# Start-up loading of the first activations and first weight group: uneven DMA pieces, x staged in the pair buffers, per-block dependency keys, a reordered matmul sequence and a shorter PE warm-up

A Trainium2 kernel in Tile, reviewed for correctness before it was run.

## The reference

~~~python
import jax, jax.numpy as jnp
from jax import lax
import numpy as np
D_MODEL = 2048
BATCH = 1
SEQ = 256
DEPTH = 2
D_CONV = 512
D_HGRN = 768
D_RET = 768
D_MIX = D_CONV + D_HGRN + D_RET
CONV_WIDTH = 31
HGRN_HEAD_DIM = 128
HGRN_HEADS = D_HGRN // HGRN_HEAD_DIM
RET_HEAD_DIM = 128
RET_HEADS = D_RET // RET_HEAD_DIM
CHUNK = 64
D_FF = 4 * D_MODEL
ROPE_BASE = 10000.0
LN_EPS = 1e-5
DEEPNORM_ALPHA = (2.0 * DEPTH) ** 0.25
DEEPNORM_BETA = (8.0 * DEPTH) ** -0.25
SPLITS = (D_CONV, D_CONV,
          D_HGRN, D_HGRN, D_HGRN, D_HGRN,
          D_RET, D_RET, D_RET, D_RET)
D_IN = sum(SPLITS)
kernel_name = 'hybrid_conv_hgrn2_retention_block'
def layer_norm(x, g, b):
    xf = x.astype(jnp.float32)
    mu = jnp.mean(xf, axis=-1, keepdims=True)
    var = jnp.mean(jnp.square(xf - mu), axis=-1, keepdims=True)
    return (xf - mu) * lax.rsqrt(var + LN_EPS) * g + b
def rope(x, positions):
    half = x.shape[-1] // 2
    inv = ROPE_BASE ** (-jnp.arange(half, dtype=jnp.float32) / half)
    ang = positions.astype(jnp.float32)[..., None] * inv
    cos = jnp.cos(ang)[:, :, None, :]
    sin = jnp.sin(ang)[:, :, None, :]
    x1, x2 = x[..., :half], x[..., half:]
    return jnp.concatenate([x1 * cos - x2 * sin, x1 * sin + x2 * cos], axis=-1)
def to_chunks(x):
    b, t, h, d = x.shape
    return x.reshape(b, t // CHUNK, CHUNK, h, d).transpose(1, 0, 3, 2, 4)
def from_chunks(x):
    n, b, h, c, d = x.shape
    return x.transpose(1, 0, 3, 2, 4).reshape(b, n * c, h, d)
def conv_mixer(a_in, gate_in, w_dw, b_dw, ln_g, ln_b):
    u = a_in.astype(jnp.float32) * jax.nn.sigmoid(gate_in.astype(jnp.float32))
    y = lax.conv_general_dilated(u, w_dw.astype(jnp.float32)[:, None, :], window_strides=(1,),
                                 padding=[(CONV_WIDTH - 1, 0)],
                                 dimension_numbers=('NWC', 'WIO', 'NWC'),
                                 feature_group_count=D_CONV) + b_dw
    return jax.nn.silu(layer_norm(y, ln_g, ln_b))
def hgrn2_mixer(q_in, f_in, i_in, g_in, lb, norm_g):
    b, t, _ = q_in.shape
    shp = (b, t, HGRN_HEADS, HGRN_HEAD_DIM)
    q = jax.nn.silu(q_in.astype(jnp.float32)).reshape(shp)
    inp = i_in.astype(jnp.float32).reshape(shp)
    lb = lb.astype(jnp.float32)
    log_sig = jax.nn.log_sigmoid(f_in.astype(jnp.float32))
    pos_lb = lb > 0
    log_lb = jnp.log(jnp.where(pos_lb, lb, 1.0))
    log_f = jnp.where(pos_lb, jnp.logaddexp(log_lb, jnp.log1p(-lb) + log_sig), log_sig)
    k = (-jnp.expm1(log_f)).reshape(shp)
    log_f = log_f.reshape(shp)
    causal = jnp.tril(jnp.ones((CHUNK, CHUNK), dtype=bool))[:, :, None]
    def step(S, xs):
        qc, kc, ic, lfc = xs
        cum = jnp.cumsum(lfc, axis=2)
        rel = cum[:, :, :, None, :] - cum[:, :, None, :, :]
        decay = jnp.where(causal, jnp.exp(jnp.where(causal, rel, 0.0)), 0.0)
        scores = jnp.einsum('bhtd,bhsd,bhtsd->bhts', qc, kc, decay)
        o = (jnp.einsum('bhts,bhse->bhte', scores, ic)
             + jnp.einsum('bhtd,bhde->bhte', qc * jnp.exp(cum), S))
        last = cum[:, :, -1:, :]
        S = (jnp.exp(last[:, :, 0, :])[..., None] * S
             + jnp.einsum('bhsd,bhse->bhde', kc * jnp.exp(last - cum), ic))
        return S, o
    S0 = jnp.zeros((b, HGRN_HEADS, HGRN_HEAD_DIM, HGRN_HEAD_DIM), jnp.float32)
    _, o = lax.scan(step, S0, (to_chunks(q), to_chunks(k), to_chunks(inp), to_chunks(log_f)))
    o = from_chunks(o)
    o = o * lax.rsqrt(jnp.mean(jnp.square(o), axis=-1, keepdims=True) + LN_EPS)
    return o.reshape(b, t, D_HGRN) * norm_g * jax.nn.sigmoid(g_in.astype(jnp.float32))
def retention_mixer(q_in, k_in, v_in, g_in, positions, gn_g, gn_b):
    b, t, _ = q_in.shape
    shp = (b, t, RET_HEADS, RET_HEAD_DIM)
    q = rope(q_in.astype(jnp.float32).reshape(shp), positions)
    k = rope(k_in.astype(jnp.float32).reshape(shp), positions) * RET_HEAD_DIM ** -0.5
    v = v_in.astype(jnp.float32).reshape(shp)
    log_gamma = jnp.log1p(-(2.0 ** (-5.0 - jnp.arange(RET_HEADS, dtype=jnp.float32))))
    idx = jnp.arange(CHUNK, dtype=jnp.float32)
    diff = idx[:, None] - idx[None, :]
    intra = jnp.where(diff >= 0, jnp.exp(log_gamma[:, None, None] * jnp.maximum(diff, 0.0)), 0.0)
    q_decay = jnp.exp(log_gamma[:, None] * (idx + 1.0))
    k_decay = jnp.exp(log_gamma[:, None] * (CHUNK - 1.0 - idx))
    chunk_decay = jnp.exp(log_gamma * CHUNK)
    def step(S, xs):
        qc, kc, vc = xs
        scores = jnp.einsum('bhtd,bhsd->bhts', qc, kc) * intra
        o = (jnp.einsum('bhts,bhse->bhte', scores, vc)
             + jnp.einsum('bhtd,bhde->bhte', qc * q_decay[:, :, None], S))
        S = (chunk_decay[:, None, None] * S
             + jnp.einsum('bhsd,bhse->bhde', kc * k_decay[:, :, None], vc))
        return S, o
    S0 = jnp.zeros((b, RET_HEADS, RET_HEAD_DIM, RET_HEAD_DIM), jnp.float32)
    _, o = lax.scan(step, S0, (to_chunks(q), to_chunks(k), to_chunks(v)))
    o = from_chunks(o)
    mu = jnp.mean(o, axis=-1, keepdims=True)
    var = jnp.mean(jnp.square(o - mu), axis=-1, keepdims=True)
    o = ((o - mu) * lax.rsqrt(var + LN_EPS)).reshape(b, t, D_RET) * gn_g + gn_b
    return jax.nn.silu(g_in.astype(jnp.float32)) * o
def setup_inputs(seed: int = 0) -> dict:
    key = jax.random.key(seed)
    ks = jax.random.split(key, 20)
    f32 = jnp.float32
    def nrm(k, shape, scale):
        return jax.random.normal(k, shape, f32) * scale
    x = nrm(ks[0], (BATCH, SEQ, D_MODEL), 1.0)
    positions = (jnp.arange(SEQ, dtype=jnp.int32)[None, :]
                 + jax.random.randint(ks[1], (BATCH, 1), 0, 1024, dtype=jnp.int32))
    return {
        'x': x,
        'positions': positions,
        'w_in': nrm(ks[2], (DEPTH, D_MODEL, D_IN), D_MODEL ** -0.5),
        'w_dw': nrm(ks[3], (DEPTH, CONV_WIDTH, D_CONV), CONV_WIDTH ** -0.5),
        'b_dw': nrm(ks[4], (DEPTH, D_CONV), 0.02),
        'conv_ln_g': 1.0 + nrm(ks[5], (DEPTH, D_CONV), 0.02),
        'conv_ln_b': nrm(ks[6], (DEPTH, D_CONV), 0.02),
        'hgrn_lb': nrm(ks[7], (DEPTH, D_HGRN), 0.1),
        'hgrn_norm_g': 1.0 + nrm(ks[8], (DEPTH, D_HGRN), 0.02),
        'ret_gn_g': 1.0 + nrm(ks[9], (DEPTH, D_RET), 0.02),
        'ret_gn_b': nrm(ks[10], (DEPTH, D_RET), 0.02),
        'w_out': nrm(ks[11], (DEPTH, D_MIX, D_MODEL), D_MIX ** -0.5 * DEEPNORM_BETA),
        'ln1_g': 1.0 + nrm(ks[12], (DEPTH, D_MODEL), 0.02),
        'ln1_b': nrm(ks[13], (DEPTH, D_MODEL), 0.02),
        'w_ff1': nrm(ks[14], (DEPTH, D_MODEL, D_FF), D_MODEL ** -0.5),
        'w_ff2': nrm(ks[15], (DEPTH, D_FF, D_MODEL), D_FF ** -0.5 * DEEPNORM_BETA),
        'ln2_g': 1.0 + nrm(ks[16], (DEPTH, D_MODEL), 0.02),
        'ln2_b': nrm(ks[17], (DEPTH, D_MODEL), 0.02),
    }
def reference(x, positions, w_in, w_dw, b_dw, conv_ln_g, conv_ln_b, hgrn_lb, hgrn_norm_g,
              ret_gn_g, ret_gn_b, w_out, ln1_g, ln1_b, w_ff1, w_ff2, ln2_g, ln2_b):
    dtype = x.dtype
    lbp = jax.nn.softmax(hgrn_lb.astype(jnp.float32), axis=0)
    lower_bounds = jnp.clip(jnp.cumsum(lbp, axis=0) - lbp[0], 0.0, 1.0 - 1e-6)
    split_idx = np.cumsum(SPLITS)[:-1].tolist()
    for l in range(DEPTH):
        proj = jnp.einsum('btd,de->bte', x, w_in[l])
        ca, cg, hq, hf, hi, hg, rq, rk, rv, rg = jnp.split(proj, split_idx, axis=-1)
        y_conv = conv_mixer(ca, cg, w_dw[l], b_dw[l], conv_ln_g[l], conv_ln_b[l])
        y_hgrn = hgrn2_mixer(hq, hf, hi, hg, lower_bounds[l], hgrn_norm_g[l])
        y_ret = retention_mixer(rq, rk, rv, rg, positions, ret_gn_g[l], ret_gn_b[l])
        mix = jnp.concatenate([y_conv, y_hgrn, y_ret], axis=-1).astype(dtype)
        h = jnp.einsum('bte,ed->btd', mix, w_out[l])
        x = layer_norm(DEEPNORM_ALPHA * x + h, ln1_g[l], ln1_b[l]).astype(dtype)
        f = jnp.square(jax.nn.relu(jnp.einsum('btd,df->btf', x, w_ff1[l])))
        h = jnp.einsum('btf,fd->btd', f, w_ff2[l])
        x = layer_norm(DEEPNORM_ALPHA * x + h, ln2_g[l], ln2_b[l]).astype(dtype)
    return x
_drawn_inputs = setup_inputs
def setup_inputs(seed=0):
    import zlib
    import numpy as np
    out = dict(_drawn_inputs(seed))
    spreads = {}
    factors = {'b_dw': 8.0,
     'conv_ln_g': 21.513,
     'conv_ln_b': 52.583,
     'hgrn_lb': 8.0,
     'hgrn_norm_g': 27.694,
     'ret_gn_g': 24.312,
     'ret_gn_b': 23.852}
    for name, (base, spread) in spreads.items():
        noise = np.random.default_rng([zlib.crc32(name.encode()), seed]).standard_normal(out[name].shape)
        drawn = base * np.exp(spread * noise) if base else spread * noise
        out[name] = __import__('jax').numpy.asarray(drawn.astype(out[name].dtype))
    for name, factor in factors.items():
        out[name] = (out[name] * factor).astype(out[name].dtype)
    return out
~~~

## The kernel before

This version passed the check below.

Parts that the change does not touch are left out, as marked.

~~~python
from contextlib import ExitStack
import numpy as np
import concourse.bass as bass
import concourse.tile as tile
from concourse import mybir
from concourse._compat import with_exitstack
F32 = mybir.dt.float32
F32R = mybir.dt.float32r
BF16 = mybir.dt.bfloat16
I32 = mybir.dt.int32
U8 = mybir.dt.uint8
AF = mybir.ActivationFunctionType
ALU = mybir.AluOpType
P = 128
DEPTH = 2
D = 2048
T = 256
KB = D // P
W = 512
CONVW = 31
EPS = 1e-5
ALPHA = (2.0 * DEPTH) ** 0.25
LEVELS = (1, 2, 4, 8, 16, 32, 64)
NCH = 4
HP = 3
ORDER = [("cg", 0), ("ca", 0), ("hf", 0), ("hq", 0), ("hg", 0), ("cg", 1), ("ca", 1),
         ("hf", 1), ("hq", 1), ("hg", 1), ("hf", 2), ("hq", 2), ("hg", 2),
         ("rq", 0), ("rk", 0), ("rg", 0), ("rq", 1), ("rk", 1), ("rq", 2), ("rk", 2),
         ("rg", 1), ("rg", 2)]
MIXK = ((4, 8), (0, 4), (12, 4))
MT = (2, 0, 1, 3)
LAZY = (3,)
WARM = 11
HEAD, TAIL = 6, 6
PACK = (("ident", P), ("tri", P), ("lbt", 12), ("hng", 12), ("rgg", 12), ("rgb", 12), ("clg", 8), ("clb", 8),
        ("cbd", 8), ("cw", 8 * CONVW), ("inv", 1), ("sgn", 1), ("lng", 3 * KB), ("lnb", 3 * KB),
        ("gk", 12), ("gq", 12), ("gq2", 12))
class Buf:
    def __init__(self, ring=None, t=None):
        self.ring, self.t, self.uses, self.log, self.slot, self.end = ring, t, 0, [], None, 0.0
class Ring:
    def __init__(self, tiles):
        self.free = [(0.0, t) for t in tiles]
    def buf(self):
        return Buf(self)
class Op:
    __slots__ = ("eng", "cost", "fn", "bufs", "deps", "succ", "left", "ready", "slack", "floor", "main", "need",
                 "end", "late", "same")
class Plan:
    CROSS, SAME = 0.22, 0.13
    def __init__(self):
        self.ops, self.last = [], {}
        self.pe_prefix = []
    def op(self, eng, cost, fn, r=(), w=(), slack=8.0, floor=8.0, need=None, after=(), chain=None, late=0.0, same=None):
        o = Op()
        o.eng, o.cost, o.fn, o.slack, o.floor, o.need, o.late = eng, cost, fn, slack, floor, need, late
        o.same = (0.0 if eng == "PE" else self.SAME) if same is None else same
        o.succ, o.ready, o.main, o.end = [], 0.0, None, None
        deps = {}
        bufs = []
        for items, wr in ((r, False), (w, True)):
            for it in items:
                b, part = it if isinstance(it, tuple) else (it, None)
                if b not in bufs:
                    bufs.append(b)
                keep = []
                for (p, pp, pw) in b.log:
                    hit = pp is None or part is None or pp == part
                    if hit and (wr or pw) and p is not o:
                        deps[p] = True
                        if wr and (part is None or pp == part):
                            continue
                    keep.append((p, pp, pw))
                keep.append((o, part, wr))
                b.log = keep
        for p in after:
            if p is not None:
                deps.setdefault(p, True)
        if chain is not None:
            p = self.last.get(chain)
            if p is not None:
                deps.setdefault(p, False)
            self.last[chain] = o
        for b in bufs:
            if b.ring is not None:
                b.uses += 1
        o.bufs = bufs
        o.deps = deps
        o.left = len(deps)
        for p, full in deps.items():
            p.succ.append((o, full))
        self.ops.append(o)
        return o
    def main(self, cost, fn, r, w):
        o = self.op("PE", cost, fn, r, w, chain="PE")
        o.main = len(self.pe_prefix)
        self.pe_prefix.append(cost)
        return o
    def run(self):
        pre = [0.0]
        for c in self.pe_prefix:
            pre.append(pre[-1] + c)
        free, avail, at = {}, {}, 0
        for o in self.ops:
            free.setdefault(o.eng, 0.0)
            avail.setdefault(o.eng, [])
            if o.left == 0:
                avail[o.eng].append(o)
        todo = len(self.ops)
        def start(o):
            t = max(free[o.eng], o.ready)
            for b in o.bufs:
                if b.ring is not None and b.t is None:
                    if not b.ring.free:
                        return None
                    t = max(t, min(f for f, _ in b.ring.free))
            return t
        while todo:
            best = None
            for e, lst in avail.items():
# ... lines 121 to 128 left out
            for o in avail[e]:
                t = start(o)
                if t is None or t > t0 + 0.12:
                    continue
                if o.main is not None:
                    k = 50.0
                elif o.need is not None:
                    k = pre[o.need.main] - pre[at] + free["PE"] - t0 - o.late
                else:
                    k = max(o.slack - (t0 - o.ready), o.floor)
                if pick is None or k < pick[0]:
                    pick = (k, t, o)
            _, t, o = pick
            avail[e].remove(o)
            for b in o.bufs:
                if b.ring is not None and b.t is None:
                    i = min(range(len(b.ring.free)), key=lambda j: b.ring.free[j][0])
                    b.slot = b.ring.free.pop(i)
                    b.t = b.slot[1]
            o.fn()
            o.end = t + o.cost
            free[e] = o.end
            seen = o.end + (2.0 if e == "DMA" else 0.0)
            if o.main is not None:
                at = o.main + 1
            for b in o.bufs:
                if b.ring is not None:
                    b.uses -= 1
                    b.end = max(b.end, seen + self.CROSS)
                    if b.uses == 0:
                        b.ring.free.append((b.end, b.slot[1]))
            for s, full in o.succ:
                if full:
                    s.ready = max(s.ready, seen + (self.CROSS if s.eng != e else s.same))
                s.left -= 1
                if s.left == 0:
                    avail[s.eng].append(s)
            todo -= 1
@with_exitstack
def block_kernel(ctx: ExitStack, tc: tile.TileContext, a: dict, out: bass.AP):
    nc = tc.nc
    V, S, G = nc.vector, nc.scalar, nc.gpsimd
    pool = ctx.enter_context(tc.tile_pool(name="sb", bufs=1))
    psum = ctx.enter_context(tc.tile_pool(name="ps", bufs=1, space=bass.MemoryType.PSUM))
    plan = Plan()
    op = plan.op
    def ring(name, n, shape, dt=F32, p=pool):
        return Ring([p.tile(list(shape), dt, name=f"{name}{i}") for i in range(n)])
    raws = ring("raw", 3, [P, 2048])
    wps = ring("wp", 6, [P, 2, 1024], F32R)
    pairbufs = ring("pair", 2, [P, 4 * W])
    acts = ring("act", 8, [P, 2, 4, T], F32R)
    r2 = ring("r2_", 11, [P, W])
    r1 = ring("r1_", 4, [P, T])
    sm = ring("sm", 6, [P, 64])
    mm = ring("mm", 4, [P, W], F32, psum)
    aux = ring("aux", 4, [P, W], F32, psum)
    def keep(name, shape, dt=F32):
        return Buf(None, pool.tile(list(shape), dt, name=name))
    def act(n, ptr=0, ps=False):
        return 0.000833 * n + (0.051 if ps else 0.093) + 0.093 * ptr
    def dve(n, ptr=0, fast=False):
        return (0.00052 if fast else 0.001042) * n + 0.069 + 0.06 * ptr
    POOLC, POW = 0.26, 1.5
    npack = sum(n for _, n in PACK)
    cst = keep("cst", [P, npack])
    C, o_ = {}, 0
    for name_, n_ in PACK:
        C[name_] = cst.t[:, o_:o_ + n_]
        o_ += n_
    ident, tri = C["ident"], C["tri"]
    hng = C["hng"].rearrange("p (l n) -> p l n", l=2)
    rgg = C["rgg"].rearrange("p (l n) -> p l n", l=2)
    rgb = C["rgb"].rearrange("p (l n) -> p l n", l=2)
    clg = C["clg"].rearrange("p (l n) -> p l n", l=2)
    clb = C["clb"].rearrange("p (l n) -> p l n", l=2)
    cbd = C["cbd"].rearrange("p (l n) -> p l n", l=2)
    cw = C["cw"].rearrange("p (l n j) -> p l n j", l=2, j=CONVW)
    lng = C["lng"].rearrange("p (l n) -> p l n", l=3)
    lnb = C["lnb"].rearrange("p (l n) -> p l n", l=3)
    lbt = C["lbt"].rearrange("p (l n) -> p l n", l=2)
    maskl = keep("maskl", [P, 7, 64], U8)
    x_nat = keep("x_nat", [P, 2, D])
    csc = keep("csc", [P, 2, T])
    u_t = keep("u_t", [P, 4, CONVW - 1 + T])
    lbs = keep("lbs", [P, 12])
    lb1, oml1 = lbs.t[:, 0:6], lbs.t[:, 6:12]
    class Unit:
        pass
    def load2(src, parts=1):
        raw, n = raws.buf(), 2048 // parts
        ops = [op("DMA", 2.92 / parts, lambda f=f: nc.sync.dma_start(
            out=raw.t[:, f * n:(f + 1) * n], in_=src[:, f * n:(f + 1) * n]), w=[(raw, f * n // 1024 if parts == 2
                                                                                else f if parts > 1 else None)],
            chain="dma") for f in range(parts)]
        return raw, ops, parts
    def unit(ld, i, spare=False):
        u = Unit()
        raw, dmas, parts = ld
        u.w, u.parts = (acts.buf() if spare else wps.buf()), max(parts // 2, 1)
        def wt():
            return u.w.t.rearrange("p s b t -> p s (b t)") if spare else u.w.t
        n = 1024 // u.parts
        u.ops = dmas[i * u.parts:(i + 1) * u.parts] if parts > 1 else dmas
        u.ops = [(o, 4.5) for o in u.ops]
        for f in range(u.parts):
            sl, pt = slice(f * n, (f + 1) * n), f if u.parts > 1 else None
            rs = slice(1024 * i + f * n, 1024 * i + (f + 1) * n)
            rk = (raw, None if parts == 1 else i * u.parts + f)
            def hi(sl=sl, rs=rs):
                S.copy(out=wt()[:, 0, sl], in_=raw.t[:, rs])
            def lo(sl=sl, rs=rs):
                V.tensor_tensor(out=wt()[:, 1, sl], in0=raw.t[:, rs], in1=wt()[:, 0, sl].bitcast(F32),
                                op=ALU.subtract)
            eng, cost = "DVE", dve(n)
            u.ops += [(op("ACT", act(n), hi, r=[rk], w=[(u.w, pt)], chain="hi"), 2.5),
                      (op(eng, cost, lo, r=[rk], w=[(u.w, pt)], chain="lo" + eng), 1.3)]
        u.wt = wt
        return u
    def needed(u, m):
        for o, late in u.ops:
            if o.need is None:
                o.need, o.late = m, late
    def mmx(u, ps, xT, i, t):
        parts = u.parts
        for kbs in ((0, 1),) if parts == 1 else ((0,), (1,)):
            def fn(kbs=kbs):
                w = u.wt().rearrange("p s (k c) -> p s k c", k=2)
                for kb in kbs:
                    k = 2 * i + kb
                    for n, (xs, ws) in enumerate(((0, 0), (0, 1), (1, 0))):
                        nc.tensor.matmul(
                            ps.t, lhsT=xT[k // 4].t[:, xs, k % 4, t * P:(t + 1) * P], rhs=w[:, ws, kb, :],
                            start=(k == 0 and n == 0), stop=(k == KB - 1 and n == 2))
            w = u.w if parts == 1 else (u.w, kbs[0])
            needed(u, plan.main(3 * len(kbs) * 0.2161, fn, [w, (xT[i // 2], i if (i // 2, parts) == (0, 2) else t)],
                                [ps]))
    def xstat(src, xT, done, head=0, tail=0, before=None, fine={}):
        ps = [mm.buf(), mm.buf()]
        order = [(i, t) for i in range(8) for t in range(2)]
        if tail:
            order = order[:16 - 2 * tail] + [(i, t) for t in range(2) for i in range(8 - tail, 8)]
        if head:
            order = [(i, 0) for i in range(head)] + [(0, 1), (1, 1), (2, 1)]
            for i in range(head, 8):
                order += [(i, 0), (i - head + 3, 1)]
            order += [(i, 1) for i in range(8) if (i, 1) not in order]
        us = {}
        for i, t in order:
            if t == 0:
                if before is not None:
                    before(i)
                if i % 2 == 0:
                    ld = load2(src[i // 2], fine.get(i, 1))
                us[i] = unit(ld, i % 2, 8 - tail <= i < 12 - tail)
            mmx(us[i], ps[t], xT, i, t)
            if i == 7:
                done(t, ps[t])
    def wstat(src, xT, dst=None):
        if dst is None:
            new = r2.buf()
            dst = (new, None, lambda: new.t)
        for b in range(2):
            ps = mm.buf()
            ld = load2(src[b])
            for h in range(2):
                u = unit(ld, h)
                for q in range(2):
                    def fn(u=u, ps=ps, h=h, q=q):
                        w = u.wt().rearrange("p s (k c) -> p s k c", k=8)
                        pv = ps.t.rearrange("p (s t) -> p s t", s=2)
                        for kb in range(4 * q, 4 * q + 4):
                            k = 8 * h + kb
                            xt = xT[k // 4].t
                            nc.tensor.matmul(pv, lhsT=w[:, 0, kb, :], rhs=xt[:, :, k % 4, :],
                                             start=(k == 0), stop=False)
                            nc.tensor.matmul(pv[:, 0, :], lhsT=w[:, 1, kb, :], rhs=xt[:, 0, k % 4, :],
                                             start=False, stop=(k == KB - 1))
                    needed(u, plan.main(4 * (0.216 + 0.109), fn, [u.w, xT[2 * h + q]], [ps]))
            low = r1.buf()
            def ev1(low=low, ps=ps):
                S.copy(out=low.t, in_=ps.t[:, T:])
            def ev2(low=low, ps=ps, b=b):
                V.tensor_tensor(out=dst[2]()[:, b * T:(b + 1) * T], in0=ps.t[:, 0:T], in1=low.t, op=ALU.add)
            op("ACT", act(T, ps=True), ev1, r=[ps], w=[low], floor=1.5)
            op("DVE", dve(T), ev2, r=[ps, low], w=[(dst[0], b if dst[1] is None else dst[1])], floor=1.5)
        return dst[0]
    def bl(ap, n):
        return ap.rearrange("p (b t) -> p b t", b=n)
    def split_act(x, blks, cols, src, r, part, n=W, ps=False, **kw):
        nb = blks.stop - blks.start
        op("ACT", act(n, ps=ps), lambda: S.copy(out=x.t[:, 0, blks, cols], in_=bl(src(), nb)),
           r=r, w=[(x, part)], **kw)
        op("DVE", dve(n), lambda: V.tensor_tensor(out=x.t[:, 1, blks, cols], in0=bl(src(), nb),
                                                  in1=x.t[:, 0, blks, cols].bitcast(F32), op=ALU.subtract),
           r=r, w=[(x, part)], **kw)
    def transpose4(src, r, **kw):
        pt = aux.buf()
        def fn():
            for i in range(4):
                nc.tensor.transpose(out=pt.t[:, i * P:(i + 1) * P], in_=src()[:, i * P:(i + 1) * P], identity=ident)
        op("PE", 0.44, fn, r=r, w=[pt], **kw)
        return pt
    def rsqrt(v, s, c0, n):
        y = s[:, c0:c0 + n]
        G.tensor_tensor(out=y, in0=v, in1=mhalf.t[:, 0:n], op=ALU.pow)
        return y
    def rsqrt1(s, mean, v):
        y = rsqrt(v, s, 37, 1)
        G.tensor_scalar(out=s[:, 48:49], in0=mean, scalar1=y, scalar2=-1.0, op0=ALU.mult, op1=ALU.mult)
    NOW, FIRST = dict(slack=-50.0, floor=-100.0), dict(slack=-200.0, floor=-300.0)
    ones = keep("ones", [P, P], F32R)
    mhalf = keep("mhalf", [P, 4])
    op("POOL", 0.2, lambda: G.memset(mhalf.t, -0.5), w=[mhalf])
    def load_c():
        nc.sync.dma_start(out=cst.t, in_=a["pack"])
    xT = [acts.buf() for _ in range(4)]
    zero = op("POOL", 0.2, lambda: G.memset(u_t.t[:, :, 0:CONVW - 1], 0.0), w=[(u_t, "pad")])
    def first_x(i):
        if i > 1 and i % 2:
            return
        raw = raws.buf()
        n, blks = (512, slice(2 * i, 2 * i + 2)) if i < 2 else (1024, slice(0, 4))
        src = a["xt"][i // 2][:, (n * i if i < 2 else 0):][:, 0:n]
        op("DMA", 1.46 * n / 1024, lambda: nc.sync.dma_start(out=raw.t[:, 0:n], in_=src), w=[raw], chain="dma", **NOW)
        split_act(xT[i // 2], blks, slice(0, T), lambda: raw.t[:, 0:n], [raw], i if i < 2 else 0, n=n, **NOW)
        if i > 1:
            whole(xT[i // 2])
    def whole(b):
        b.log = [(p, None, w) for p, _, w in b.log]
    wz = keep("wz", [P, W], BF16)
    op("DVE", 0.2, lambda: V.memset(wz.t, 0.0), w=[wz])
    wps_ = aux.buf()
    def warm():
        for _ in range(WARM):
            nc.tensor.matmul(wps_.t, lhsT=wz.t[:, 0:P], rhs=wz.t, start=True, stop=True)
    op("PE", 0.43 * WARM, warm, r=[wz], w=[wps_])
    def setup(after):
        op("DMA", 0.9, load_c, w=[cst], after=after, slack=0, floor=-10)
        op("DVE", 0.2, lambda: V.tensor_scalar(out=ones.t, in0=ident, scalar1=0.0, scalar2=1.0, op0=ALU.mult,
                                               op1=ALU.add), r=[cst], w=[ones])
        mraw, pos, wk, kq = r2.buf(), r2.buf(), r2.buf(), r2.buf()
        op("DMA", 0.6, lambda: nc.sync.dma_start(out=mraw.t[:, 0:448], in_=a["maskl"]), w=[mraw], after=after)
        op("DMA", 0.5, lambda: nc.sync.dma_start(out=pos.t[:, 0:T].bitcast(I32),
                                                 in_=a["pos"].partition_broadcast(P)), w=[pos], after=after)
        op("DVE", 0.3, lambda: V.tensor_copy(out=maskl.t, in_=mraw.t[:, 0:448].rearrange("p (a b) -> p a b", a=7)),
           r=[mraw], w=[maskl])
        def t1():
            posf, ang, kf = pos.t[:, T:], wk.t[:, 0:T], wk.t[:, T:]
            V.tensor_copy(out=posf, in_=pos.t[:, 0:T].bitcast(I32))
            V.tensor_scalar(out=ang, in0=posf, scalar1=C["inv"], scalar2=None, op0=ALU.mult)
            V.tensor_scalar(out=kq.t[:, 0:T].bitcast(I32), in0=ang, scalar1=float(1.0 / (2 * np.pi)), scalar2=None,
                            op0=ALU.mult)
            V.tensor_copy(out=kf, in_=kq.t[:, 0:T].bitcast(I32))
            c1, c2, c3 = 6.25, 0.03125, 63.0 * 2.0 ** -15
            c4 = float(np.float32(2 * np.pi - c1 - c2 - c3))
            for c in (c1, c2, c3, c4):
                V.scalar_tensor_tensor(out=ang, in0=kf, scalar=-c, in1=ang, op0=ALU.mult, op1=ALU.add)
            lim = 3.1415925
            V.tensor_scalar(out=ang, in0=ang, scalar1=lim, scalar2=-lim, op0=ALU.min, op1=ALU.max)
        op("DVE", 3.0, t1, r=[cst], w=[pos, wk, kq])
        def t2():
# ... lines 391 to 399 left out
        def l1():
            m, e = lt.t[:, 0:6], lt.t[:, 6:18]
            V.tensor_tensor(out=m, in0=lbt[:, 0], in1=lbt[:, 1], op=ALU.max)
            for i in range(2):
                V.tensor_tensor(out=e[:, 6 * i:6 * i + 6], in0=lbt[:, i], in1=m, op=ALU.subtract)
        def l2():
            S.activation(out=lt.t[:, 18:30], in_=lt.t[:, 6:18], func=AF.Sigmoid)
            S.activation(out=lt.t[:, 30:42], in_=lt.t[:, 6:18], func=AF.Sigmoid, scale=-1.0)
        def l3():
# ... lines 409 to 415 left out
            V.tensor_tensor(out=lb1, in0=sp[:, 0:6], in1=sp[:, 6:12], op=ALU.add)
            V.tensor_tensor(out=lb1, in0=lb1, in1=sp[:, 0:6], op=ALU.subtract)
            V.tensor_scalar(out=lb1, in0=lb1, scalar1=0.0, scalar2=1.0 - 1e-6, op0=ALU.max, op1=ALU.min)
            V.tensor_scalar(out=oml1, in0=lb1, scalar1=-1.0, scalar2=1.0, op0=ALU.mult, op1=ALU.add)
        op("DVE", 0.4, l1, r=[cst], w=[lt])
        op("ACT", 1.6, l2, w=[lt])
        op("DVE", 1.6, l3, r=[lt], w=[lbs, lt])
    def norm_stats(po, n, w, then, r=()):
        s = sm.buf()
        def fn():
            for i in range(n):
                V.bn_stats(out=s.t[:, 6 * i:6 * i + 6], in_=po.t[:, i * w:(i + 1) * w])
            for i in range(n):
                V.bn_aggr(out=s.t[:, 24 + 2 * i:26 + 2 * i], in_=s.t[:, 6 * i:6 * i + 6])
            then(s.t)
        op("DVE", n * (dve(w) + 0.09) + 0.14, fn, r=[po, *r], w=[s])
        return s
    def vslice(vt, col, tt):
        return vt[col // W][tt].t[:, col % W:col % W + P]
    def out_heads(units, r, vt, col0):
        po = aux.buf()
        c_ = [col0, col0 + P]
        vb = [vt[c // W][t] for c in c_ for t in range(2)]
        def fn():
            for h in range(2):
                b00, b01, b11 = units(h)
                c = c_[h]
                nc.tensor.matmul(po.t[:, (2 * h) * P:(2 * h + 1) * P], lhsT=b00, rhs=vslice(vt, c, 0),
                                 start=True, stop=True)
                nc.tensor.matmul(po.t[:, (2 * h + 1) * P:(2 * h + 2) * P], lhsT=b01, rhs=vslice(vt, c, 0),
# ... lines 446 to 450 left out
    def hgrn_gates(l, p, pr, pair):
# ... lines 452 to 455 left out
        if l:
            for h in range(2):
                c = 2 * p + h
                def fn(h=h, c=c):
                    sl = slice(h * T, (h + 1) * T)
                    S.activation(out=Tt()[:, sl], in_=Tt()[:, sl], func=AF.Identity, scale=oml1[:, c:c + 1],
# ... lines 462 to 466 left out
    def hgrn(l, p, pair, gate, vt, mixT):
# ... lines 468 to 473 left out
        def sums(prod, n, ring, dst):
# ... lines 475 to 479 left out
            op("DVE", dve(n), lambda: V.tensor_tensor(out=part(1), in0=bl(x.t, nb), in1=part(0).bitcast(F32),
                                                      op=ALU.subtract), r=[x], w=[mk])
            def fn():
                for i in range(2):
                    nc.tensor.matmul(bl(dst.t[:, 0:n], nb), lhsT=ones.t, rhs=part(i), start=i == 0, stop=i == 1)
# ... lines 485 to 580 left out
    def ret(l, p, pair, gate, vt, mixT):
        Q, K, Z, Y = (pv(pair, i) for i in range(4))
# ... lines 583 to 614 left out
        s = norm_stats(po, 4, P, scaled, [cst])
        def rs():
            mv = s.t[:, 24:32].rearrange("p (n two) -> p n two", two=2)
            nb = s.t[:, 48:52]
# ... lines 619 to 641 left out
    def conv_taps(l, acc, b0):
        for j in range(CONVW):
            def fn(j=j):
                for b in (b0, b0 + 1):
                    d = acc.t[:, (b - b0) * T:(b - b0 + 1) * T]
# ... lines 647 to 654 left out
    def conv(l, accs, mixT):
        for t in range(2):
# ... lines 657 to 663 left out
            s = norm_stats(pn, 1, W, lambda s: V.tensor_scalar(
                out=s[:, 26:27], in0=s[:, 25:26], scalar1=EPS, scalar2=None, op0=ALU.add))
            def rs(s=s):
                rsqrt1(s.t, s.t[:, 24:25], s.t[:, 26:27])
            op("POOL", POW + POOLC, rs, r=[mhalf], w=[s])
# ... lines 669 to 671 left out
            pt = transpose4(lambda on=on: on.t, [on, cst])
            def aff(sg=sg, z=z, pt=pt):
                for b in range(4):
                    sl = slice(b * P, (b + 1) * P)
# ... lines 676 to 683 left out
    class Norm:
        def __init__(self, gsrc, bsrc, n, first, last=False):
            self.g, self.b, self.n, self.first, self.last = gsrc, bsrc, n, first, last
            self.s = [sm.buf(), sm.buf()]
# ... lines 688 to 709 left out
        def norm(self, t):
            if self.xT is None and not self.last:
                self.xT = [acts.buf() for _ in range(4)]
            s = self.s[t]
            mean, rstd, nb = (lambda: s.t[:, 24:25]), (lambda: s.t[:, 37:38]), (lambda: s.t[:, 48:49])
# ... lines 715 to 717 left out
            op("DVE", 0.2, aggr, w=[s], **FIRST)
            def rs():
                rsqrt1(s.t, mean(), s.t[:, 26:27])
            op("POOL", POW + POOLC, rs, r=[(s, "x"), mhalf], w=[(s, "r")], **FIRST)
            direct = range(4) if self.last else [c for c in range(4) if c not in LAZY]
            for c in direct:
                op("DVE", dve(W, 1), lambda c=c: V.scalar_tensor_tensor(
                    out=self.y(t, c), in0=self.y(t, c), scalar=mean(), in1=self.gb[c][0].t, op0=ALU.subtract,
                    op1=ALU.mult), r=[(s, "x"), self.gb[c][0]], w=[(x_nat, (t, c))], **NOW)
            for c in range(4):
                xk = (x_nat, (t, c))
                if c in direct:
                    op("DVE", dve(W, 1), lambda c=c: V.scalar_tensor_tensor(
                        out=self.y(t, c), in0=self.y(t, c), scalar=rstd(), in1=self.gb[c][1].t, op0=ALU.mult,
                        op1=ALU.add), r=[(s, "r"), self.gb[c][1]], w=[xk], **NOW)
                else:
                    op("ACT", act(W, 2), lambda c=c: S.activation(
                        out=self.y(t, c), in_=self.y(t, c), func=AF.Identity, scale=rstd(), bias=nb()),
                       r=[(s, "r")], w=[xk], **NOW)
                if self.last:
                    op("DMA", 0.8, lambda c=c: nc.sync.dma_start(
                        out=out[t * P:(t + 1) * P, c * W:(c + 1) * W], in_=self.y(t, c)), r=[xk], **NOW)
                    continue
                cols = slice(t * P, (t + 1) * P)
                if c not in LAZY:
                    if c not in direct:
                        self.affine(c, t, **NOW)
                    pt = transpose4(lambda c=c: self.y(t, c), [xk, cst], **NOW)
                    split_act(self.xT[c], slice(0, 4), cols, lambda pt=pt: pt.t, [pt], t, ps=True, **NOW)
                else:
                    pt = transpose4(lambda c=c: self.y(t, c), [xk, cst], **NOW)
                    z = r2.buf()
                    def fn(c=c, pt=pt, z=z):
                        for b in range(4):
                            k = 4 * c + b
                            S.activation(out=z.t[:, b * P:(b + 1) * P], in_=pt.t[:, b * P:(b + 1) * P],
                                         func=AF.Identity, scale=lng[:, self.n, k:k + 1], bias=lnb[:, self.n, k:k + 1])
                    op("ACT", 4 * act(P, 2, True), fn, r=[pt, cst], w=[z], **NOW)
                    split_act(self.xT[c], slice(0, 4), cols, lambda z=z: z.t, [z], t, **NOW)
        def affine(self, c, t, **kw):
            xk = (x_nat, (t, c))
            for i, o in ((0, ALU.mult), (1, ALU.add)):
                op("DVE", dve(W), lambda i=i, o=o: V.tensor_tensor(
                    out=self.y(t, c), in0=self.y(t, c), in1=self.gb[c][i].t, op=o), r=[self.gb[c][i]], w=[xk], **kw)
        def rest(self):
            self.after = (plan.last["PE"],)
            for c in LAZY:
                self.load(c)
                for t in range(2):
                    self.affine(c, t, slack=8.0)
    def residual(c, t, ps, first, **kw):
        y = x_nat.t[:, t, c * W:(c + 1) * W]
        def fn():
            if first:
                V.scalar_tensor_tensor(out=y, in0=y, scalar=ALPHA, in1=ps.t, op0=ALU.mult, op1=ALU.add)
            else:
                V.tensor_tensor(out=y, in0=y, in1=ps.t, op=ALU.add)
        op("DVE", dve(W), fn, r=[ps], w=[(x_nat, (t, c))], **kw)
    norm = None
    for l in range(DEPTH):
        mixT = [acts.buf() for _ in range(4)]
        vt = []
        def vgroup(g, **kw):
            tl = []
            vt.append(tl)
            def done(t, ps):
                v = r2.buf()
                op("ACT", act(W, ps=True), lambda: S.copy(out=v.t, in_=ps.t), r=[ps], w=[v], floor=1.5)
                tl.append(v)
            xstat(a["wv"][l, g], xT, done, **kw)
        if l == 0:
            def before(i):
                first_x(i)
                if i == 3:
                    setup((plan.last["PE"],))
            vgroup(0, before=before, fine={0: 4, 2: 2, 4: 2, 6: 2})
            whole(xT[0])
        else:
            vgroup(0, head=HEAD)
            norm.rest()
        pairs, gates = {}, {}
        for i, (kind, p) in enumerate(ORDER):
            if (kind, p) == ("hf", 2):
                vgroup(1)
            if (kind, p) == ("rq", 0):
                vgroup(2)
            if kind in ("hf", "rq"):
                pair = pairbufs.buf()
                pairs[kind[0], p] = pair
            dst = None
            if kind in ("rq", "rk"):
                dst = (pairs["r", p], "Q" if kind == "rq" else "K", pv(pairs["r", p], 0 if kind == "rq" else 1))
            pr = wstat(a["wp"][l, i], xT, dst)
            if l == 0 and i == 1:
                op("DMA", 6.0, lambda: nc.sync.dma_start(out=x_nat.t, in_=a["x"].rearrange("(t p) d -> p t d", p=P)),
                   w=[x_nat], after=(plan.last["PE"],))
            if kind == "hf":
                hgrn_gates(l, p, pr, pair)
            elif kind == "hq":
                Qv = pv(pair, 2)
                op("ACT", act(W), lambda Qv=Qv, pr=pr: S.activation(out=Qv(), in_=pr.t, func=AF.Sigmoid), r=[pr],
                   w=[(pair, "Q")])
                op("DVE", dve(W), lambda Qv=Qv, pr=pr: V.tensor_tensor(out=Qv(), in0=pr.t, in1=Qv(), op=ALU.mult),
                   r=[pr], w=[(pair, "Q")])
            elif kind == "hg":
                gate = r2.buf()
                op("ACT", act(W), lambda gate=gate, pr=pr: S.activation(out=gate.t, in_=pr.t, func=AF.Sigmoid),
                   r=[pr], w=[gate])
                hgrn(l, p, pairs["h", p], gate, vt, mixT)
            elif kind in ("cg", "ca"):
# ... lines 828 to 830 left out
                if kind == "cg":
                    op("ACT", act(W), lambda uv=uv, pr=pr: S.activation(out=uv(), in_=bl(pr.t, 2), func=AF.Sigmoid),
                       r=[pr], w=uk)
                else:
                    op("DVE", dve(W), lambda uv=uv, pr=pr: V.tensor_tensor(out=uv(), in0=bl(pr.t, 2), in1=uv(),
                                                                           op=ALU.mult), r=[pr], w=uk)
                    if p == 0:
# ... lines 838 to 841 left out
            elif kind == "rg":
                gate = r2.buf()
                op("ACT", act(W), lambda gate=gate, pr=pr: S.activation(out=gate.t, in_=pr.t, func=AF.Sigmoid),
                   r=[pr], w=[gate])
                op("DVE", dve(W), lambda gate=gate, pr=pr: V.tensor_tensor(out=gate.t, in0=pr.t, in1=gate.t,
                                                                           op=ALU.mult), r=[pr], w=[gate])
                ret(l, p, pairs["r", p], gate, vt, mixT)
        for g in range(4):
# ... lines 850 to 853 left out
            held = {}
            xstat(a["wo"][l, g], mixT, (lambda t, ps: held.__setitem__(t, ps)) if g == 0 else
                  (lambda t, ps: norm.add(g, t, ps)), tail=TAIL if g == 3 else 0)
        xT = norm.xT
        for c in range(NCH):
            fT = [acts.buf() for _ in range(4)]
            def square_t(t, ps):
                r = r2.buf()
                op("ACT", act(W, ps=True), lambda: S.activation(out=r.t, in_=ps.t, func=AF.Relu), r=[ps], w=[r])
                op("DVE", dve(W), lambda: V.tensor_tensor(out=r.t, in0=r.t, in1=r.t, op=ALU.mult), w=[r])
                pt = transpose4(lambda: r.t, [r, cst])
                split_act(fT[0], slice(0, 4), slice(t * P, (t + 1) * P), lambda: pt.t, [pt], t, ps=True)
            if c == 0:
                xstat(a["w1x"][l], xT, square_t, head=HEAD)
                norm.rest()
            for q in range(2 if c == 0 else 0, 8):
                r = wstat(a["w1"][l, 8 * c + q - 2], xT)
                f = r2.buf()
                op("DVE", dve(W), lambda f=f, r=r: V.scalar_tensor_tensor(
                    out=f.t, in0=r.t, scalar=0.0, in1=r.t, op0=ALU.max, op1=ALU.mult), r=[r], w=[f], floor=1.5)
                o = (2 * q) % 4
                split_act(fT[q // 2], slice(o, o + 2), slice(0, T), lambda f=f: f.t, [f], ("o", o), floor=1.5)
            lastc = c == NCH - 1
            for g in range(4):
                if lastc and g == 1:
                    norm = Norm(a["l2g"][l], a["l2b"][l], 2 * l + 1, False, l == DEPTH - 1)
                    norm.add(0, 0, held[0])
                    norm.add(0, 1, held[1])
# ... lines 882 to 933 left out
def kernel(**inputs):
# ... lines 935 to 969 left out
    for name, v in a.items():
        v = np.ascontiguousarray(v)
        arrays["in_" + name] = v
        aps[name] = nc.dram_tensor("in_" + name, v.shape, mybir.dt.from_np(v.dtype), kind="ExternalInput").ap()
    out = nc.dram_tensor("out", (T, D), F32, kind="ExternalOutput").ap()
# ... lines 975 to 979 left out
~~~

## The change

The change shortens the start of layer 0. The first weight tile is loaded in pieces of 512, 512 and 1024 columns, with x blocks 0 and 1 queued ahead of the first piece and blocks 2 and 3 between the second and the third, so that the first matmuls can begin sooner. The x tiles are staged in the two pair buffers, which are idle at that point, so the three raw buffers serve weights only. Within each step of the first group, all products with the high weight part run before those with the low part, and the warm-up drops from 11 to 9 matmuls.

~~~diff
--- before.py
+++ after.py
@@ -29,9 +29,9 @@
          ("rg", 1), ("rg", 2)]
 MIXK = ((4, 8), (0, 4), (12, 4))
 MT = (2, 0, 1, 3)
 LAZY = (3,)
-WARM = 11
+WARM = 9
 HEAD, TAIL = 6, 6
 PACK = (("ident", P), ("tri", P), ("lbt", 12), ("hng", 12), ("rgg", 12), ("rgb", 12), ("clg", 8), ("clb", 8),
         ("cbd", 8), ("cw", 8 * CONVW), ("inv", 1), ("sgn", 1), ("lng", 3 * KB), ("lnb", 3 * KB),
         ("gk", 12), ("gq", 12), ("gq2", 12))
@@ -214,57 +214,63 @@
     lbs = keep("lbs", [P, 12])
     lb1, oml1 = lbs.t[:, 0:6], lbs.t[:, 6:12]
     class Unit:
         pass
-    def load2(src, parts=1):
-        raw, n = raws.buf(), 2048 // parts
-        ops = [op("DMA", 2.92 / parts, lambda f=f: nc.sync.dma_start(
-            out=raw.t[:, f * n:(f + 1) * n], in_=src[:, f * n:(f + 1) * n]), w=[(raw, f * n // 1024 if parts == 2
-                                                                                else f if parts > 1 else None)],
-            chain="dma") for f in range(parts)]
-        return raw, ops, parts
+    def load2(src, sizes=(2048,), ahead=None):
+        raw, pieces, o = raws.buf(), [], 0
+        for f, n in enumerate(sizes):
+            if ahead is not None:
+                ahead(f)
+            key = (raw, None if len(sizes) == 1 else f)
+            d = op("DMA", 2.92 * n / 2048, lambda o=o, n=n: nc.sync.dma_start(
+                out=raw.t[:, o:o + n], in_=src[:, o:o + n]), w=[key], chain="dma")
+            pieces.append((o, n, key, d))
+            o += n
+        return raw, pieces
     def unit(ld, i, spare=False):
         u = Unit()
-        raw, dmas, parts = ld
-        u.w, u.parts = (acts.buf() if spare else wps.buf()), max(parts // 2, 1)
+        raw, pieces = ld
+        mine = [q for q in pieces if q[0] < 1024 * i + 1024 and q[0] + q[1] > 1024 * i]
+        u.w, u.parts = (acts.buf() if spare else wps.buf()), len(mine)
         def wt():
             return u.w.t.rearrange("p s b t -> p s (b t)") if spare else u.w.t
-        n = 1024 // u.parts
-        u.ops = dmas[i * u.parts:(i + 1) * u.parts] if parts > 1 else dmas
-        u.ops = [(o, 4.5) for o in u.ops]
-        for f in range(u.parts):
-            sl, pt = slice(f * n, (f + 1) * n), f if u.parts > 1 else None
-            rs = slice(1024 * i + f * n, 1024 * i + (f + 1) * n)
-            rk = (raw, None if parts == 1 else i * u.parts + f)
+        u.ops = [(q[3], 4.5) for q in mine]
+        for f, (o, n, rk, _) in enumerate(mine):
+            o, n = max(o - 1024 * i, 0), min(n, 1024)
+            sl, rs, pt = slice(o, o + n), slice(1024 * i + o, 1024 * i + o + n), f if u.parts > 1 else None
             def hi(sl=sl, rs=rs):
                 S.copy(out=wt()[:, 0, sl], in_=raw.t[:, rs])
             def lo(sl=sl, rs=rs):
                 V.tensor_tensor(out=wt()[:, 1, sl], in0=raw.t[:, rs], in1=wt()[:, 0, sl].bitcast(F32),
                                 op=ALU.subtract)
-            eng, cost = "DVE", dve(n)
             u.ops += [(op("ACT", act(n), hi, r=[rk], w=[(u.w, pt)], chain="hi"), 2.5),
-                      (op(eng, cost, lo, r=[rk], w=[(u.w, pt)], chain="lo" + eng), 1.3)]
+                      (op("DVE", dve(n), lo, r=[rk], w=[(u.w, pt)], chain="loDVE"), 1.3)]
         u.wt = wt
         return u
     def needed(u, m):
         for o, late in u.ops:
             if o.need is None:
                 o.need, o.late = m, late
-    def mmx(u, ps, xT, i, t):
+    def mmx(u, ps, xT, i, t, by_block=False, late=False):
         parts = u.parts
         for kbs in ((0, 1),) if parts == 1 else ((0,), (1,)):
             def fn(kbs=kbs):
                 w = u.wt().rearrange("p s (k c) -> p s k c", k=2)
-                for kb in kbs:
+                todo = [(kb, xs, ws) for kb in kbs for xs, ws in ((0, 0), (0, 1), (1, 0))]
+                if late:
+                    todo = [(kb, xs, ws) for ws in range(2) for kb in kbs for xs in range(2) if not (xs and ws)]
+                for n, (kb, xs, ws) in enumerate(todo):
                     k = 2 * i + kb
-                    for n, (xs, ws) in enumerate(((0, 0), (0, 1), (1, 0))):
-                        nc.tensor.matmul(
-                            ps.t, lhsT=xT[k // 4].t[:, xs, k % 4, t * P:(t + 1) * P], rhs=w[:, ws, kb, :],
-                            start=(k == 0 and n == 0), stop=(k == KB - 1 and n == 2))
+                    nc.tensor.matmul(
+                        ps.t, lhsT=xT[k // 4].t[:, xs, k % 4, t * P:(t + 1) * P], rhs=w[:, ws, kb, :],
+                        start=(2 * i + kbs[0] == 0 and n == 0), stop=(k == KB - 1 and n == len(todo) - 1))
             w = u.w if parts == 1 else (u.w, kbs[0])
-            needed(u, plan.main(3 * len(kbs) * 0.2161, fn, [w, (xT[i // 2], i if (i // 2, parts) == (0, 2) else t)],
-                                [ps]))
-    def xstat(src, xT, done, head=0, tail=0, before=None, fine={}):
+            if by_block:
+                xk = [(xT[0], (2 * i + kb) % 4) for kb in kbs]
+            else:
+                xk = [(xT[i // 2], t)]
+            needed(u, plan.main(3 * len(kbs) * 0.2161, fn, [w, *xk], [ps]))
+    def xstat(src, xT, done, head=0, tail=0, before=None, ahead=None, fine={}):
         ps = [mm.buf(), mm.buf()]
         order = [(i, t) for i in range(8) for t in range(2)]
         if tail:
             order = order[:16 - 2 * tail] + [(i, t) for t in range(2) for i in range(8 - tail, 8)]
@@ -278,11 +284,11 @@
             if t == 0:
                 if before is not None:
                     before(i)
                 if i % 2 == 0:
-                    ld = load2(src[i // 2], fine.get(i, 1))
+                    ld = load2(src[i // 2], fine.get(i, (2048,)), None if i else ahead)
                 us[i] = unit(ld, i % 2, 8 - tail <= i < 12 - tail)
-            mmx(us[i], ps[t], xT, i, t)
+            mmx(us[i], ps[t], xT, i, t, ahead is not None and i < 2, ahead is not None)
             if i == 7:
                 done(t, ps[t])
     def wstat(src, xT, dst=None):
         if dst is None:
@@ -343,18 +349,29 @@
     def load_c():
         nc.sync.dma_start(out=cst.t, in_=a["pack"])
     xT = [acts.buf() for _ in range(4)]
     zero = op("POOL", 0.2, lambda: G.memset(u_t.t[:, :, 0:CONVW - 1], 0.0), w=[(u_t, "pad")])
+    xraw = [pairbufs.buf(), pairbufs.buf()]
+    def load_x(c, b, n):
+        o, key, keys = (c % 2) * 1024 + b * T, (xraw[c // 2], 4 * c + b), [(xT[c], b + i) for i in range(n)]
+        raw, x = xraw[c // 2], xT[c]
+        op("DMA", 0.365 * n, lambda: nc.sync.dma_start(out=raw.t[:, o:o + n * T],
+                                                       in_=a["xt"][c][:, b * T:(b + n) * T]),
+           w=[key], chain="dma", **NOW)
+        def src():
+            return bl(raw.t[:, o:o + n * T], n)
+        op("ACT", act(n * T), lambda: S.copy(out=x.t[:, 0, b:b + n, :], in_=src()), r=[key], w=keys, **NOW)
+        op("DVE", dve(n * T), lambda: V.tensor_tensor(out=x.t[:, 1, b:b + n, :], in0=src(),
+                                                      in1=x.t[:, 0, b:b + n, :].bitcast(F32), op=ALU.subtract),
+           r=[key], w=keys, **NOW)
+        if c:
+            whole(xT[c])
     def first_x(i):
-        if i > 1 and i % 2:
-            return
-        raw = raws.buf()
-        n, blks = (512, slice(2 * i, 2 * i + 2)) if i < 2 else (1024, slice(0, 4))
-        src = a["xt"][i // 2][:, (n * i if i < 2 else 0):][:, 0:n]
-        op("DMA", 1.46 * n / 1024, lambda: nc.sync.dma_start(out=raw.t[:, 0:n], in_=src), w=[raw], chain="dma", **NOW)
-        split_act(xT[i // 2], blks, slice(0, T), lambda: raw.t[:, 0:n], [raw], i if i < 2 else 0, n=n, **NOW)
-        if i > 1:
-            whole(xT[i // 2])
+        if i in (2, 4, 6):
+            load_x(i // 2, 0, 4)
+    def first_blocks(f):
+        if f != 1:
+            load_x(0, f, 2)
     def whole(b):
         b.log = [(p, None, w) for p, _, w in b.log]
     wz = keep("wz", [P, W], BF16)
     op("DVE", 0.2, lambda: V.memset(wz.t, 0.0), w=[wz])
@@ -789,9 +806,10 @@
             def before(i):
                 first_x(i)
                 if i == 3:
                     setup((plan.last["PE"],))
-            vgroup(0, before=before, fine={0: 4, 2: 2, 4: 2, 6: 2})
+            halves = (1024, 1024)
+            vgroup(0, before=before, ahead=first_blocks, fine={0: (512, 512, 1024), 2: halves, 4: halves, 6: halves})
             whole(xT[0])
         else:
             vgroup(0, head=HEAD)
             norm.rest()
~~~

## The check

The check is the build for the chip, then a run in the instruction-level simulator with its race detector on. The run must end, and the outputs must be finite and agree with the reference within bounds. The ways it can end:

A. it passes
B. a data race: two accesses to the same memory (SBUF, PSUM or DRAM) that nothing orders, a PSUM bank conflict among them
C. a semaphore race: a wait that different increments can meet, or an increment or clear that is not ordered with a wait and can change what the wait sees
D. deadlock or hang: instructions wait on each other for ever, whether the build finds the cycle, the simulator stops, or the run times out
E. NaN or inf turns up in an output or on the way
F. wrong values: finite, but they differ from the reference by more than the check allows
G. a read of memory that was never written or still holds another tile's data, or an access out of bounds
H. the build refuses the kernel: no space, an operand or instruction that the hardware rules do not allow, or a check of the builder such as low-precision accumulation
I. the chip stops the program with an error

## The review, before the run

`Plan` fixes the order in which instructions are issued and picks the ring tile that each buffer gets. Tile then supplies the semaphores from tile accesses. The main risk is therefore a dependency key that lets a reader be issued before its writer, or a slot that is reused too early.

**x blocks against matmuls (least trusted place).**
- `first_blocks` runs for f = 0, 1, 2 and skips 1. It calls `load_x(0, 0, 2)` and `load_x(0, 2, 2)`, which write keys {0,1} and {2,3} of `xT[0]`.
- `mmx` with `by_block` reads `(xT[0], (2 * i + kb) % 4)` for i < 2, which gives keys 0 to 3, one per k block.
- The ACT copy and the DVE subtract list the same keys, so the subtract depends on the copy and replaces it in the log. A matmul waiting on the subtract therefore has both halves.
- For c = 1, 2, 3, `first_x` runs at i = 2, 4, 6, before that trip's `mmx`. `whole(xT[c])` sets those keys to None, so the read `(xT[i // 2], t)` matches.
- After the group, `whole(xT[0])` restores plain matching for `wstat`.

**Staging in `xraw`.**
- Each pair tile has 4·512 = 2048 columns. Offset `(c % 2) * 1024 + b * T` gives c=0: 0–511 and 512–1023; c=1: 1024–2047. c=2 and c=3 fill the second buffer the same way.
- Keys `4 * c + b` are 0, 2, 4 in the first buffer and 8, 12 in the second. DMA and readers share the key.
- Uses are counted per op, and the slot returns after the last subtract.
- The first real user, `hf` 0, needs projections that follow the whole first group in the PE chain. It can neither take a slot before `xraw[1]` nor wait on something that waits for it.

**Weight pieces.**
- Sizes (512, 512, 1024): unit 0 selects (0,512) and (512,512), so `parts` is 2. Unit 1 selects only (1024,1024), since 512 + 512 > 1024 is false.
- Unit 1 gets `sl` 0:1024, `rs` 1024:2048, part None and raw key 2.
- Halves: each unit gets exactly one piece.
- Default (2048,): both units see the single piece. `max(o - 1024 * i, 0)` and `min(n, 1024)` give 0 and 1024, with `rs` starting at 1024·i as before.
- Loop variables are bound as lambda defaults or belong to one `load_x` call.

**PSUM groups.**
- With `late`, `todo` is ws=0: (kb,0),(kb,1) for each kb, then ws=1: (kb,0). That is the same three products per block.
- `start` needs `2 * i + kbs[0] == 0 and n == 0`, so it fires once per bank, on the first matmul issued. The second half of unit 0 has `kbs[0]` = 1 and does not start again.
- `stop` falls on k = 15 at the last index in both orders. For i = 7, `parts` is 1 and n = 5.
- The PSUM page of the Trainium skill warns that a second clearing start in a bank drops partial sums. None occurs, and t = 0 and t = 1 have separate `mm` banks.

**Rings and deadlock.** x no longer takes a slot from the three raws. The fourth weight tile waits for the first, whose splits need only `wps` slots. The first six units fit, and the seventh waits for matmuls whose inputs come earlier in the DMA chain. No cycle is visible.

**Other.**
- Shapes: `bl(raw, n)` gives [P, n, 256], matching `x.t[:, 0, b:b + n, :]`. The dtypes are those of the old split.
- No tile is added, so space is unchanged.
- `WARM` touches only a scratch bank that nothing reads.
- Other `xstat` calls shown pass no `ahead`, so they keep the old order and keys.
- Numerics: only the summation order changes.

The remaining doubt is the greedy issue order, which shifts with the new costs, and an omitted caller that might use the old integer `parts`. None of the callers shown does.

Chances: A 93%, B 1%, C 0.5%, D 1.5%, E 0.5%, F 1.5%, G 1%, H 1%, I 0%.

Forecast: A

## The result

The version passed the check. It also gave the right result on a Trainium2 chip.

## Why

The check passed and the chip result was right. No variant with a part removed is shown, so each slip below is a reading of the code, not run.

**Issue order.** `Plan` calls `o.fn()` in the order it picks. Tile derives semaphores from the accesses in that order. A wrong key would let a matmul be issued before the copy that fills its operand, so that the matmul would read unwritten memory or data left by an earlier use of the buffer.

**x blocks.** `load_x(0, 0, 2)` and `load_x(0, 2, 2)` list `keys` as `(xT[c], b + i)`, so the four blocks of `xT[0]` carry keys 0 to 3. For i = 0 the two matmul calls read keys 0 and 1. For i = 1 the single call reads 2 and 3, by `(2 * i + kb) % 4`. The DVE subtract depends on the ACT copy of the same keys, so waiting on the subtract covers both halves. Had these matmuls used the key `t` like the others, the i = 1 call would have depended on block 0 or 1 while reading blocks 2 and 3.

For c = 1, 2 and 3, `whole(xT[c])` turns the keys to None before the reading `mmx` is created, so the `t` key matches every writer. After the first group, `whole(xT[0])` does the same for the later `vgroup` calls, which again read with `t`.

**Weight pieces.** Unit 0 has two pieces of 512, hence two parts. The view `"p s (k c) -> p s k c"` with k = 2 makes each k block 512 columns, so part 0 is exactly block 0 and part 1 exactly block 1. Two pieces of another split, such as 256 and 768, would also give two parts, but block 0 would then read columns that only part 1 fills. The other tiles in this group are loaded as `halves`, one piece per unit, so their matmuls wait for the whole unit.

**Accumulation.** The `late` list has three products per k block: all with `ws` 0, then `ws` 1 with `xs` 0. The start flag requires `2 * i + kbs[0] == 0 and n == 0`. It is true once per bank, since the second call of unit 0 has `kbs[0]` equal to 1. Dropping `kbs[0]` from the test would start again at block 1 and lose block 0's sum. The stop flag falls on the last entry of i = 7, where k is 15 and n is 5 in either order.

**Slots.** The two `xraw` buffers take the two pair slots. Their use counts are fixed when the ops are created: nine for the first and six for the second. In code order, the last x load comes before the i = 6 matmuls, and in the lines shown the first `hf` pair is written from projections later in the PE chain. So a pair buffer may wait for x staging, but x staging does not wait for a later pair. Taking x out of `raws` also leaves all three of those slots to weights.

**Warm-up.** `WARM` sets how many zero matmuls go to a scratch bank, each with its own start and stop, and the cost that the plan gives them, which can shift the issue order. No warm-up product enters a result in the lines shown.

The evidence does not show whether the start became faster. The lines left out, with any further `xstat` callers in them, are covered only by the passing result.

## On a chip

A simulator pass leaves open how PSUM's written-bits stand when the kernel begins on a chip: the Trainium skill's page on PSUM says they persist from the previous kernel in the same process, and in the code the single start per bank of the changed group removes that dependence. Whether nine warm-up matmuls release the clock gate in time is a matter of speed only, and nothing shown measures it; the chip run did confirm the values.

## The review in hindsight

The forecast was right. The deciding steps were matching the `by_block` keys 0 to 3 against the keys that `load_x` writes, counting the start flag with `kbs[0]`, and placing the first `hf` pair after the first group in the PE chain.

One step is inexact: "After the group, `whole(xT[0])` restores plain matching for `wstat`." `wstat` reads `xT[2 * h + q]` with no part, and the test `hit = pp is None or part is None or pp == part` matches every key already. The call changes what the later `xstat` groups match, whose key is `t`: without it, they would name only blocks 0 and 1, though the PE chain already puts them after the first group, which waits for all four.

The review also noted two parts for unit 0 without saying that 512 columns must equal one k block for the part keys to be sound. The view in `mmx` shows that they do. Neither point touches the conclusion.

## What to carry to other kernels

When loads are cut into finer pieces with dependency keys, check that every reader names the keys of all the bytes it reads, that piece borders agree with the reader's block size, and that keys are widened again before readers with another key scheme arrive. When matmuls of one accumulation group are reordered, count the start and stop flags over every call: one start for the group in its bank, on the first matmul issued, because a second start while the group is open makes the next product overwrite the earlier sum. When a borrowed buffer is used for staging, show that its next owner comes after the staging in the dependency order.
